# A change to a kernel

A Trainium2 kernel in raw Bass. Each change is traced through the code before it is run; then its result is given, and at the end why.

## The inputs

From the reference program:

~~~python
D_MODEL = 1024
BATCH = 1
SEQ = 512
DEPTH = 1
NSA_HEADS = 8
NSA_KV_GROUPS = 2
NSA_HEAD_DIM = 64
CMP_LEN = 32
CMP_STRIDE = 16
CMP_HIDDEN = 256
SEL_BLOCK = 64
SEL_TOPK = 16
WINDOW = 512
MLA_HEADS = 8
MLA_NOPE = 64
MLA_ROPE = 32
MLA_V = 64
MLA_Q_RANK = 384
MLA_KV_RANK = 256
ROPE_THETA = 10000.0
D_FF = 4 * D_MODEL
Q_BLOCK = 128
EPS = 1e-6
FORCE_BONUS = 1000.0
NSA_HG = NSA_HEADS // NSA_KV_GROUPS
NSA_Q_DIM = NSA_HEADS * NSA_HEAD_DIM
NSA_KV_DIM = NSA_KV_GROUPS * NSA_HEAD_DIM
IN_SPLITS = (NSA_Q_DIM, NSA_KV_DIM, NSA_KV_DIM, NSA_KV_DIM, NSA_KV_DIM, NSA_KV_DIM, NSA_KV_DIM,
             3 * NSA_HEADS, MLA_Q_RANK, MLA_KV_RANK, MLA_ROPE, D_MODEL, D_MODEL)
IN_DIM = sum(IN_SPLITS)
MIX_WIDTH = D_MODEL
M_HEADS = 4
M_HEAD_DIM = (MIX_WIDTH // 2) // M_HEADS
M_WIDTH = M_HEADS * M_HEAD_DIM
CONV_WIDTH = 4
CHUNK = 64
D_HEADS = 4
D_HEAD_DIM = (MIX_WIDTH // 2) // (2 * D_HEADS)
D_WIDTH = D_HEADS * 2 * D_HEAD_DIM
P_HEADS = 8
N_KEYS = 128
P_TOPK = 16
def setup_inputs(seed=0):
    out = dict(first_inputs(seed))
    for name, value in second_inputs(seed + 1).items():
        if name != "x":
            out[name + "_2"] = value
    return out
def setup_inputs(seed=0):
    import zlib
    import numpy as np
    out = dict(_drawn_inputs(seed))
    spreads = {}
    factors = {'b_ada': 3.286,
     'g_mix': 4.855,
     'pe_ck': 8.0,
     'w_ck1': 2.669,
     'pe_cv': 6.224,
     'g_cq': 8.0,
     'g_ckv': 8.0,
     'ada_b_2': 3.416,
     'norm1_g_2': 8.0,
     'conv_b_2': 25.184,
     'mlstm_norm_g_2': 8.0,
     'lambda_q1_2': 3.866,
     'lambda_k1_2': 3.61,
     'lambda_q2_2': 4.738,
     'lambda_k2_2': 4.072,
     'diff_norm_g_2': 8.0,
     'norm2_g_2': 8.0,
     'peer_w_query_2': 3.432,
     'peer_sub_keys_2': 3.425,
     'peer_u_2': 3.867,
     'peer_v_2': 3.453,
     'final_g_2': 8.416}
    for name, (base, spread) in spreads.items():
        noise = np.random.default_rng([zlib.crc32(name.encode()), seed]).standard_normal(out[name].shape)
        drawn = base * np.exp(spread * noise) if base else spread * noise
        out[name] = __import__('jax').numpy.asarray(drawn.astype(out[name].dtype))
    for name, factor in factors.items():
        out[name] = (out[name] * factor).astype(out[name].dtype)
    return out
~~~

## The kernel

This version passes the check below. Parts that the changes do not touch are left out, as marked.

~~~python
from contextlib import ExitStack
import numpy as np
import concourse.bass as bass
from concourse import mybir
ALU = mybir.AluOpType
ACT = mybir.ActivationFunctionType
AXX = mybir.AxisListType.X
F32 = mybir.dt.float32
U32 = mybir.dt.uint32
P = 128
D = 1024
S = 512
T = S // P
KD = D // P
FF = 4 * D
EPS = 1e-6
BIG = 1e30
NH, NG, HG, DH = 8, 2, 4, 64
NC = S // 16 - 1
CMP_END0, CMP_STRIDE = 31, 16
MLA_SCALE = 96.0 ** -0.5
NSA_SCALE = 64.0 ** -0.5
MH = 4
PH, PK, NKEY = 8, 16, 128
NEXP = NKEY * NKEY
# ... lines 26 to 42 stand in the diff
    _s = slot_of(_n)
    PREVIOUS[_n] = _seen.get(_s)
    TURN[_n] = 0 if PREVIOUS[_n] is None else TURN[PREVIOUS[_n]] + 1
    _seen[_s] = _n
    PE_BEFORE[_n + 1] = PE_BEFORE[_n] + on_pe(_n)
    DVE_BEFORE[_n + 1] = DVE_BEFORE[_n] + (not on_pe(_n))
MIX_FENCE = 6
STREAM = [
# ... lines 51 to 54 left out
    ("pqa", [(4, 4)] * 4), ("pqb", [(4, 4)] * 4),
]
BLOCK0, MM0, EV0, MM_THROUGH = {}, {}, {}, []
_b = _m = _e = 0
for _name, _blocks in STREAM:
    BLOCK0[_name], MM0[_name], EV0[_name] = _b, _m, _e
# ... lines 61 to 78 left out
NORMS = [("x", 8), ("cq", 3), ("ckv", 2), ("mid", 8), ("fin", 16), ("n2", 8)]
SHIFTED = ["x", "mid", "fin", "n2"]
# ... lines 81 to 85 left out
def build(nc, ap, out):
    with ExitStack() as ctx:
        def sb(name, shape, dt=F32):
            return ctx.enter_context(nc.sbuf_tensor(name, shape, dt))
        def sem(name):
            return ctx.enter_context(nc.semaphore(name))
        PS = ctx.enter_context(nc.psum_tensor("PS", [P, 8, 512], F32))
        ring = [sb(f"ring{i}", [P, BLK]) for i in range(2)]
        xT = sb("xT", [P, KD, S])
        hT = sb("hT", [P, KD, S])
# ... lines 96 to 106 left out
        def area(kib, *dims, parts=P):
            n = int(np.prod(dims))
            o = int(kib * 256)
            assert o + n <= ARENA, (kib, dims)
            a = arena[0:parts, o:o + n]
            if len(dims) == 2:
                return a.rearrange("p (a b) -> p a b", a=dims[0])
            if len(dims) == 3:
                return a.rearrange("p (a b c) -> p a b c", a=dims[0], b=dims[1])
            return a
        def prow(name, a=0, b=None, rows=slice(0, P)):
            w = dict(PARAMS)[name]
            return prm[rows, PCOL[name] + a:PCOL[name] + (w if b is None else b)]
        def const(name, rows=slice(0, P)):
            return cst[rows, CCOL[name]:CCOL[name] + dict(CONSTS)[name]]
# ... lines 122 to 124 left out
        vtok = area(28, T, 256)
        qm = area(72, 8, S)
        km = area(0, 8, S)
        vm = area(64, T, S)
        alibi = area(72, 8, S)
        biasc = area(88, T, 8, NC)
# ... lines 131 to 156 left out
        mv = area(57, T, S)
        dv = area(65, T, S)
        zG = area(73, S)
        grow = area(75, 8, S)
        abc = area(91, 4, S)
        abcm = area(99, 4, S)
        catT = area(0, 8, S)
        pqt = area(0, 16, S)
        skw = area(32, 16, NKEY)
# ... lines 166 to 174 stand in the diff
        eidx = area(112, T, NSLOT).bitcast(U32)
        gate = area(114, T, NSLOT)
        dots = area(116, NSLOT)
        wexp = area(117, T, NSLOT)
        tkv = area(119, 16, PK)
        tki = area(120, 16, PK).bitcast(U32)
        tkf = area(121, 2, PK)
        fpos = area(122, NSLOT).bitcast(U32)
# ... lines 183 to 185 left out
        fval = area(123.5, NSLOT)
# ... lines 187 to 189 left out
        def small(a, n, rows=slice(0, P)):
            return smalls[rows, a:a + n]
# ... lines 192 to 209 left out
        evac = sem("evac")
# ... lines 211 to 219 left out
        stored = sem("stored")
# ... lines 221 to 233 left out
        def fence(eng, name):
            k = fences[name] = fences.get(name, 0) + 1
            eng.drain().then_inc(stage_done, 1)
            eng.wait_ge(stage_done, 3 * k)
        def tile(i):
            return slice(i * P, (i + 1) * P)
        def bank(b, n=512, rows=slice(0, P)):
            return PS[rows, b, 0:n]
        def block_arrived(pe, n):
            pe.wait_ge(w_loaded[n % 2], 16 * (n // 2 + 1))
        def norm_act(act, name, src, n, dst=None, shift=None, ready=None, second=None):
            b, k = NORM0[name]
            i = 0
            for c in range(n):
                if ready is not None:
                    ready(c)
                for gain in (1.0,) if second is None else (1.0, second(c)):
# ... lines 251 to 255 left out
            m = P if second is None else 2 * P
            act.activation(stat[:, 0:m], stat[:, 0:m], ACT.Sqrt).then_inc(nrm_rt, 1)
            if shift is not None:
# ... lines 259 to 286 left out
        def normed(pe, name, c):
            pe.wait_ge(nrm_sh, KD * SHIFTED.index(name) + c + 1)
        def norm_inverse(dve, name, n):
# ... lines 290 to 293 left out
            dve.tensor_scalar(stat[:, 0:P], bank(7, P), 1.0 / (n * P), EPS, ALU.mult, ALU.add).then_inc(nrm_ms, 1)
# ... lines 295 to 334 left out
        def ada_bias(dve, own, dst, n0, n1, bias):
            dve.wait_ge(ada_taken, n1)
# ... lines 337 to 339 left out
        def chunk_pe(pe, name, j, lhs, rhs, dst=None, n=512, pre=None):
            if EV0[name] + j >= 2:
                pe.wait_ge(evac, EV0[name] + j - 1)
            o = bank(j % 2, n) if dst is None else dst
            for a, (l, r) in enumerate(zip(lhs, rhs)):
                if pre is not None:
                    pre(a)
                ins = pe.matmul(o, l, r, start=(a == 0), stop=(a == len(lhs) - 1))
            ins.then_inc(mm_done, 1)
        def layer_pe(pe, name, nblk, kc, act_in, pre=None, after=None):
# ... lines 350 to 359 left out
        def layer_pe_loop(pe, name, nblk, kc, act_in, n=512, pre=None):
            per = BLK // kc // P
            with pe.Fori(0, nblk // 2) as i:
                for s in range(2):
                    pe.wait_ge(w_loaded[s], i * 16 + 16 * (BLOCK0[name] // 2 + 1))
                    w = ring[s][:, :].rearrange("p (k m) -> p k m", k=kc)
                    for m in range(per):
                        j = s * per + m
                        pe.wait_ge(evac, i * (2 * per) + EV0[name] + j - 1)
# ... lines 369 to 374 left out
        class Attention:
# ... lines 376 to 429 left out
            def act(self, act):
                U = self.units
                for u in range(len(U) + 10):
                    if u - 9 in self.last and self.out_act is not None:
                        t = U[u - 9]["tile"]
                        act.wait_ge(self.tok_turned, t + 1)
                        act.activation(self.out_act[:, :, tile(t)], bank(2 + u % 2).rearrange("p (c t) -> p c t", c=4),
                                       ACT.Copy).then_inc(self.tok_out, 1)
# ... lines 438 to 447 left out
                    if 0 <= v < len(U):
# ... lines 449 to 452 left out
                        act.activation(self.probT[0:r, v % 3, 0:n], PS[0:r, 2 + v % 2, 0:n], ACT.Copy).then_inc(self.copied, 1)
# ... lines 454 to 489 left out
        class Pairs:
# ... lines 491 to 532 left out
            def act(self, act):
                U = self.pairs
                for u in range(len(U) + 5):
# ... lines 536 to 540 left out
                    if 0 <= v < len(U):
                        for i, unit in enumerate(U[v]["units"]):
# ... lines 543 to 546 left out
                            act.activation(self.probT[0:r, 2 * (v % 2) + i, 0:n], PS[0:r, 4 + i, 0:n], ACT.Copy).then_inc(self.copied, 1)
# ... lines 548 to 569 left out
        def pair_unit(t, q, k, bias, scale, v, o, gain, probT, opens, closes):
# ... lines 571 to 576 left out
            return dict(
# ... lines 578 to 585 left out
                values=lambda b: [(o, v(kb), probT[:, b, tile(kb)], opens and kb == 0, closes and kb == t) for kb in range(t + 1)])
        def nsa_pairs():
            U = []
            for t in range(T):
                def compressed(g, t=t):
# ... lines 591 to 610 left out
                    return dict(
# ... lines 612 to 616 left out
                        values=lambda b: [(PS[g * DH:(g + 1) * DH, 6, tile(a)], vcm[0:NC, g * DH:(g + 1) * DH],
                                           probN[0:NC, b, tile(a)], a == 0, False) for a in range(HG)])
                U.append(dict(tile=t, units=[compressed(g) for g in range(NG)]))
                for br in range(2):
                    for c in range(HG):
                        def head(g, br=br, c=c, t=t):
                            rows = slice(g * DH, (g + 1) * DH)
# ... lines 624 to 631 left out
        def mla_pairs():
            U = []
            for t in range(T):
                for c in range(HG):
                    def head(g, c=c, t=t):
# ... lines 637 to 642 left out
        def softmax_unit(t, q, k, bias, scale, v, o, rsum, probT):
            n = (t + 1) * P
            return dict(
# ... lines 646 to 652 left out
                values=lambda b: [(o, [(probT[:, b, tile(kb)], v(kb)) for kb in range(t + 1)])])
# ... lines 654 to 665 left out
        def mlstm_units():
            U = []
            for t in range(T):
                for h in range(MH):
# ... lines 670 to 676 left out
                    U.append(dict(
# ... lines 678 to 684 left out
                        values=lambda b, h=h, t=t: [(PS[:, 4, tile(h)],
# ... lines 686 to 695 left out
        def head_ms(dve, own, att):
            own(dve.tensor_tensor(otmp, otok, otok, ALU.mult))
            own(dve.tensor_reduce(ss4[:, 0:4], heads(otmp, MH), AXX, ALU.add))
            dve.tensor_scalar(ss4[:, 0:4], ss4[:, 0:4], 1.0 / P, EPS, ALU.mult, ALU.add).then_inc(att.ms_ready, 1)
# ... lines 700 to 730 left out
        def dif_out(dve, own, t, b):
            return dve.tensor_scalar(catT[:, MH:2 * MH, tile(t)], bank(b).rearrange("p (c t) -> p c t", c=4),
# ... lines 733 to 735 left out
        def gab_pe(pe, u):
# ... lines 737 to 740 left out
            if part == 0:
                if j % 4 == 0:
                    block_arrived(pe, g)
                if j > 0:
                    pe.wait_ge(evac, EV0["gab"] + j)
            w = ring[g % 2][:, :].rearrange("p (k m) -> p k m", k=KD)
            for k in range(4 * part, 4 * part + 4):
                ins = pe.matmul(bank(7), w[:, k, tile(j % 4)], hT[:, k, :], start=(k == 0), stop=(k == KD - 1))
            if part == 1:
                ins.then_inc(mm_done, 1)
        def gab_dve(dve, u):
            j = u // 2 - 1
            if 0 <= j < 16 and u % 2 == 0:
                dve.wait_ge(mm_done, MM0["gab"] + j + 1)
                dve.tensor_copy(gT[:, j, :], bank(7)).then_inc(evac, 1)
        def on_pe_part(pe, u):
# ... lines 757 to 759 left out
            if part == 0:
                if j == 0:
                    block_arrived(pe, BLOCK0["on"])
                else:
                    pe.wait_ge(evac, EV0["on"] + j)
            w = ring[BLOCK0["on"] % 2][:, :].rearrange("p (k m) -> p k m", k=4)
            for k in range(2 * part, 2 * part + 2):
                ins = pe.matmul(bank(7), w[:, k, tile(j)], onT[:, k, :], start=(k == 0), stop=(k == 3))
            if part == 1:
                ins.then_inc(mm_done, 1)
        def on_dve_part(dve, u):
            j = u // 2 - 1
            if 0 <= j < 8 and u % 2 == 0:
# ... lines 773 to 775 left out
                dve.tensor_tensor(gT[:, j, :], gT[:, j, :], bank(7), ALU.mult).then_inc(evac, 1)
        def in2b_pe(pe, u):
# ... lines 778 to 781 left out
            if part == 0:
                if j % 4 == 0:
                    block_arrived(pe, g)
                if j >= 2:
                    pe.wait_ge(evac, EV0["in2b"] + j - 1)
            w = ring[g % 2][:, :].rearrange("p (k m) -> p k m", k=KD)
            for k in range(4 * part, 4 * part + 4):
                lhs, rhs = (w[:, k, tile(j % 4)], hT[:, k, :]) if j < 8 else (hT[:, k, tile(j - 8)], w[:, k, :])
                ins = pe.matmul(bank(5 + j % 2), lhs, rhs, start=(k == 0), stop=(k == KD - 1))
            if part == 1:
                ins.then_inc(mm_done, 1)
        def in2b_dve(dve, u):
            j = u // 2 - 1
            if 0 <= j < 12 and u % 2 == 0:
                dve.wait_ge(mm_done, MM0["in2b"] + j + 1)
                dve.tensor_copy(dqk[:, j, :] if j < 8 else dv[:, j - 8, :], bank(5 + j % 2)).then_inc(evac, 1)
        def half_layer(name, banks, per, kc, act_in, take):
            def on_pe(pe, u):
# ... lines 800 to 803 left out
                if k == 0:
                    if j % per == 0:
                        block_arrived(pe, g)
                    if j >= 2:
                        pe.wait_ge(evac, EV0[name] + j - 1)
                w = ring[g % 2][:, :].rearrange("p (k m) -> p k m", k=kc)
                ins = pe.matmul(bank(banks + j % 2), w[:, k, tile(j % per)], act_in[:, k, :], start=(k == 0), stop=(k == 3))
                if k == 3:
                    ins.then_inc(mm_done, 1)
            def on_dve(dve, u):
                j = u // 4 - 1
                if 0 <= j < 8 and u % 4 == 0:
                    dve.wait_ge(mm_done, MM0[name] + j + 1)
                    take(dve, j, bank(banks + j % 2)).then_inc(evac, 1)
            return on_pe, on_dve
        def take_out2(dve, j, products):
            return dve.scalar_tensor_tensor(out=xT[:, j, :], in0=products, scalar=modc2[:, 16 + j:17 + j],
                                            in1=xT[:, j, :], op0=ALU.mult, op1=ALU.add)
# ... lines 822 to 832 left out
        sk_loaded, sk_done = sem("subkeys_loaded"), sem("subkey_scores")
        dot_ok, gate_ok, wexp_ok, diag_ok = sem("dots"), sem("gates"), sem("expert_weights"), sem("diagonals")
        v_dve, v_pe = sem("values_added_dve"), sem("values_added_pe")
        x_turned = sem("x_turned")
        gr_act = sem("gate_rows_act")
        gr_pe = sem("gate_rows_pe")
        lam_s, lam_e = sem("lam_sums"), sem("lam_exps")
        silu_c = sem("silu_c")
# ... lines 841 to 847 stand in the diff
        block = ctx.enter_context(nc.Block())
        @block.sync
        def _(sp):
            sp.wait_ge(ada_first[3], 16)
            for n in range(NBLK):
                if n >= 2:
                    sp.wait_ge(mm_done, MM_THROUGH[n - 2])
                src = n if n < BLOCK0["pqb"] else n - 4
# ... lines 856 to 862 stand in the diff
            pe.wait_ge(ready, 1)
            ada_take(pe, 0)
            norm_pe(pe, "x", KD)
            ada_take(pe, 1)
            ada_take(pe, 2)
            pe.wait_ge(cst_loaded, 16)
# ... lines 869 to 871 left out
            for n in range(4):
                g = BLOCK0[name] + n
                block_arrived(pe, g)
                w = ring[g % 2][:, :].rearrange("p (k m) -> p k m", k=KD)
                for m in range(4 if n < 3 else 2):
                    chunk_pe(pe, name, 4 * n + m, [w[:, k, tile(m)] for k in range(KD)], [hT[:, k, :] for k in range(KD)],
                             pre=(lambda k: normed(pe, "x", k)) if n == m == 0 else None)
                    if 4 * n + m >= 6:
                        ada_take(pe, 4 + 4 * n + m - 6)
            for t in range(T):
                chunk_pe(pe, name, 14 + t, [hT[:, k, tile(t)] for k in range(KD)],
# ... lines 883 to 888 left out
                if t == 2:
                    pe.wait_ge(g_sig, 1)
                    for q in range(T):
# ... lines 892 to 895 left out
            for r in range(2):
                n = BLOCK0["ck"] + r
                block_arrived(pe, n)
                w = ring[n % 2][:, :].rearrange("p (l m) -> p l m", l=16)
# ... lines 900 to 925 left out
            w = ring[BLOCK0["uq"] % 2][:, 0:3 * D].rearrange("p (k m) -> p k m", k=3)
            for h in range(NH):
                chunk_pe(pe, "uq", h, [w[:, k, tile(h)] for k in range(3)], [cqT[:, k, :] for k in range(3)])
            block_arrived(pe, BLOCK0["ukv"])
            w = ring[BLOCK0["ukv"] % 2][:, 0:2 * D].rearrange("p (k m) -> p k m", k=2)
            for c in range(4):
                chunk_pe(pe, "uq", 8 + c, [w[:, k, tile(c)] for k in range(2)], [ckvT[:, k, :] for k in range(2)])
            for t in range(T):
                chunk_pe(pe, "uq", 12 + t, [ckvT[:, k, tile(t)] for k in range(2)], [w[:, k, 512:1024] for k in range(2)])
# ... lines 935 to 938 left out
            w = ring[BLOCK0["om"] % 2][:, :].rearrange("p (k m) -> p k m", k=4)
            for m in range(8):
                chunk_pe(pe, "on", 8 + m, [w[:, k, tile(m)] for k in range(4)], [omT[:, k, :] for k in range(4)])
            layer_pe(pe, "out1", 2, KD, lambda k: yT[:, k, :], pre=lambda k: pe.wait_ge(y_tmp, k + 1),
# ... lines 943 to 946 left out
            layer_pe_loop(pe, "fc1", 8, KD, lambda k: hT[:, k, :], pre=lambda k: normed(pe, "mid", k))
            fence(pe, "pe")
            def after_fc2(j):
                norm_after(pe, "fin", j)
                for n in {3: range(12, 16), 6: range(16, 20)}.get(j, ()):
# ... lines 952 to 962 left out
            for n in range(5):
                g = BLOCK0[name] + n
                block_arrived(pe, g)
                w = ring[g % 2][:, :].rearrange("p (k m) -> p k m", k=KD)
                for m in range(1 if n == 2 else 4):
                    j = 4 * n + m - (3 if n > 2 else 0)
                    if n == 3:
                        chunk_pe(pe, name, j, [hT[:, k, tile(m)] for k in range(KD)], [w[:, k, :] for k in range(KD)])
                    else:
                        chunk_pe(pe, name, j, [w[:, k, tile(m)] for k in range(KD)], [hT[:, k, :] for k in range(KD)],
                                 pre=(lambda k: normed(pe, "fin", k)) if j == 0 else None)
# ... lines 974 to 979 left out
                    if j == 15:
                        pe.wait_ge(gr_act, 3)
                        for t in range(T):
# ... lines 983 to 988 left out
            dif.pe(pe)
            fence(pe, "pe")
            for j in range(8):
                w = ring[(BLOCK0["out2"] + j // 4) % 2][:, :].rearrange("p (k m) -> p k m", k=KD)
                chunk_pe(pe, "out2", 8 + j, [w[:, k, tile(j % 4)] for k in range(4, KD)], [catT[:, k, :] for k in range(4, KD)])
                norm_after(pe, "n2", j)
# ... lines 995 to 1002 stand in the diff
                return pe.matmul(o, pqt[:, c, tile(t)], skw[:, c, :], start=True, stop=True)
            def turn(src, t, half, b):
# ... lines 1005 to 1031 stand in the diff
            ins.then_inc(g2_pe, 1)
            def scores_of(t):
                pe.wait_ge(pk_ev, PH - 1 + t)
                for c in range(16):
                    ins = sub_scores(t, c)
                ins.then_inc(sk_done, 1)
            def values(n0, n1):
                for n in range(n0, n1):
                    if not on_pe(n):
                        continue
                    t, k = n // NSLOT, PE_BEFORE[n]
# ... lines 1043 to 1049 stand in the diff
                        ins = pe.matmul(bank(6 + b), diag[:, k % NDIAG, :], rows[slot_of(n)][:, D + b * 512:D + (b + 1) * 512],
                                        start=opens, stop=closes)
                    ins.then_inc(v_pe, 1)
            scores_of(1)
            for j in range(16):
                g = BLOCK0["pqb"] + j // 4
                if j % 4 == 0:
                    block_arrived(pe, g)
                w = ring[g % 2][:, :].rearrange("p (k m) -> p k m", k=KD)
# ... lines 1059 to 1085 stand in the diff
            act.dma_start(prm[:, :], ap["params"]).then_inc(prm_loaded, 16)
            act.wait_ge(prm_loaded, 16)
            act.activation(scl[:, 8:16], prow("c2"), ACT.Silu).then_inc(silu_c, 1)
            act.wait_ge(ada_first[0], 16)
            act.dma_start(xT[:, :, :], ap["xT"]).then_inc(x_loaded, 16)
            act.dma_start(cst[:, :], ap["consts"]).then_inc(cst_loaded, 16)
            act.wait_ge(x_loaded, 16)
            norm_act(act, "x", lambda c: xT[:, c, :], KD, lambda c: hT[:, c, :], lambda c: modc[:, c:c + 1])
# ... lines 1094 to 1097 left out
            for j in range(18):
                act.wait_ge(mm_done, MM0[n] + j + 1)
                if j < 14:
                    act.activation(zT[:, j, :], bank(j % 2), ACT.Copy).then_inc(evac, 1)
                else:
                    act.activation(vtok[:, j - 14, :], bank(j % 2, 256), ACT.Copy).then_inc(evac, 1)
# ... lines 1104 to 1110 left out
                if j == 16:
                    act.wait_ge(g_turn, 1)
                    act.activation(gtok, PS[:, 6, 0:96], ACT.Copy)
# ... lines 1114 to 1131 left out
            norm_act(act, "mid", lambda c: xT[:, c, :], KD, lambda c: hT[:, c, :], lambda c: modc[:, 24 + c:25 + c],
                     ready=lambda c: act.wait_ge(evac, EV0["out1"] + c + 1))
            with act.Fori(0, 4) as i:
                for j in range(8):
                    act.wait_ge(evac, i * 8 + (EV0["fc1"] + j + 1))
# ... lines 1137 to 1139 left out
            norm_act(act, "fin", lambda c: xT[:, c, :], KD, lambda c: hT[:, c, :], lambda c: modc2[:, c:c + 1],
                     ready=lambda c: act.wait_ge(evac, EV0["fc2"] + c + 1), second=lambda c: prow("g_final", c, c + 1))
            n = "in2a"
            for j in range(17):
                act.wait_ge(mm_done, MM0[n] + j + 1)
                if j < 8:
                    ins = act.activation(uT[:, j, 3:S + 3], bank(j % 2), ACT.Copy)
                elif j == 8:
                    ins = act.activation(zG, bank(j % 2), ACT.Copy)
                elif j < 13:
                    ins = act.activation(mv[:, j - 9, :], bank(j % 2), ACT.Copy)
                else:
                    ins = act.activation(mo[:, j - 13, :], bank(j % 2), ACT.Sigmoid)
                ins.then_inc(evac, 1)
# ... lines 1154 to 1161 left out
                if j == 12:
                    act.wait_ge(gr, 1)
                    act.activation(grow[0:4, 6, :], grow[0:4, 5, :], ACT.Copy, scale=-1.0).then_inc(gr_act, 1)
# ... lines 1165 to 1167 left out
                if j == 15:
                    act.wait_ge(gr_pe, 1)
                    act.activation(abc, PS[:, 2:6, :], ACT.Copy).then_inc(gr_act, 1)
                    act.wait_ge(gr_pe, 2)
                    act.activation(tok8, PS[:, 6, 0:32], ACT.Copy)
            fence(act, "act")
            mls.act(act)
            fence(act, "act")
# ... lines 1176 to 1189 stand in the diff
                act.activation(gate[:, t, s16], gate[:, t, s16], ACT.Exp, accum_out=gsum[:, 0, head % PH:head % PH + 1])\
                   .then_inc(pk_ex, 1)
            def copy_scores(t):
                act.wait_ge(sk_done, PH + t)
                act.wait_ge(pk_top, t)
                act.activation(sc.rearrange("p (a b c) n -> p b a (c n)", a=2, b=4),
                               PS[:, 2:6, :].rearrange("p b (a n) -> p b a n", a=2), ACT.Copy).then_inc(pk_ev, 1)
            def weights(n0, n1):
                for n in range(n0, n1):
                    t, e = n // NSLOT, n % NSLOT
                    if n % PK == 0:
                        act.wait_ge(gate_ok, n // PK + 1)
                    act.wait_ge(dot_ok, n + 1)
                    own(act.activation(dots[:, e:e + 1], dots[:, e:e + 1], ACT.Gelu))
                    act.activation(wexp[:, t, e:e + 1], dots[:, e:e + 1], ACT.Copy, scale=gate[:, t, e:e + 1]).then_inc(wexp_ok, 1)
                    if on_pe(n):
                        k = PE_BEFORE[n]
                        act.wait_ge(wexp_ok, n + 1)
                        if k >= NDIAG:
                            act.wait_ge(v_pe, k + 1 - NDIAG)
                        act.activation(diag[:, k % NDIAG, :], ident, ACT.Copy, scale=wexp[:, t, e:e + 1]).then_inc(diag_ok, 1)
                    if n % PK == EXP_AT and n // PK + 2 < NHEAD:
                        gate_exps(n // PK + 2)
                    if e == 5 * PK + 8 and 0 <= t < T - 1:
                        copy_scores(t + 1)
# ... lines 1215 to 1239 stand in the diff
                act.wait_ge(mm_done, MM0["pqb"] + j + 1)
                act.activation(pqt[:, j, 256:512], bank(j % 2, 256), ACT.Copy).then_inc(evac, 1)
                weights(PQB_PICK[j], PQB_PICK[j + 1])
            weights(PQB_PICK[16], NPICK)
            act.wait_ge(fin_ms, T)
            act.activation(ssf[:, 0:1], ssf[:, 0:1], ACT.Sqrt).then_inc(fin_rt, 1)
        @block.vector
        def _(dve):
# ... lines 1248 to 1253 left out
            own(dve.scalar_tensor_tensor(out=scl[:, 0:8], in0=modc[:, 8:16], scalar=1.0, in1=prow("g_mix"),
                                         op0=ALU.add, op1=ALU.mult))
# ... lines 1256 to 1258 left out
            norm_apply(dve, "x", lambda c: xT[:, c, :], KD, lambda c: hT[:, c, :], lambda c: scl[:, c:c + 1])
# ... lines 1260 to 1262 left out
            dve.wait_ge(evac, EV0["in1"] + 8)
# ... lines 1264 to 1288 left out
            def rotate(src, dst):
                own(dve.tensor_tensor(rt[rope_k, 0, :], src[rope_k, :], const("rope", rope_k), ALU.mult))
                own(dve.tensor_tensor(rt[rope_k, 1, :], src[rope_s, :], const("rope", rope_s), ALU.mult))
                return dve.tensor_tensor(dst, rt[rope_k, 0, :], rt[rope_k, 1, :], ALU.add)
            own(rotate(zT[:, 13, :], km[rope_k, 0, :]))
            own(dve.tensor_copy(km[rope_k, 1:8, :], km[rope_k, 0:1, :].to_broadcast([32, 7, S])))
            for j in range(16):
                dve.wait_ge(mm_done, MM0["uq"] + j + 1)
                b = bank(j % 2)
# ... lines 1298 to 1305 left out
                ins.then_inc(evac, 1)
# ... lines 1307 to 1309 left out
            for j in range(8, 16):
# ... lines 1311 to 1313 left out
                dve.tensor_tensor(ytmp[:, j % 2, :], gT[:, j, :], bank(j % 2), ALU.mult).then_inc(evac, 1)
                dve.wait_ge(evac, EV0["on"] + j + 1)
                dve.tensor_tensor(yT[:, j - 8, :], gT[:, j - 8, :], ytmp[:, j % 2, :], ALU.add).then_inc(y_tmp, 1)
            def residual(name, mod, gcol, before=None, done=0):
                for j in range(8):
                    if before is not None:
                        before(j)
                    dve.wait_ge(mm_done, MM0[name] + done + j + 1)
                    dve.scalar_tensor_tensor(out=xT[:, j, :], in0=bank(j % 2), scalar=mod[:, gcol + j:gcol + j + 1],
                                             in1=xT[:, j, :], op0=ALU.mult, op1=ALU.add).then_inc(evac, 1)
            residual("out1", modc, 16)
            own(dve.scalar_tensor_tensor(out=scl[:, 0:8], in0=modc[:, 32:40], scalar=1.0, in1=prow("g_mlp"),
                                         op0=ALU.add, op1=ALU.mult))
            norm_dve(dve, "mid", lambda c: xT[:, c, :], KD, lambda c: hT[:, c, :], lambda c: scl[:, c:c + 1])
# ... lines 1328 to 1330 left out
            with dve.Fori(0, 4) as i:
                for j in range(8):
                    dve.wait_ge(mm_done, i * 8 + (MM0["fc1"] + j + 1))
                    dve.wait_ge(fc_sq, i * 8 + (j + 1))
                    dve.tensor_scalar(rbuf[:, j % 2, :], bank(j % 2), 0.0, None, ALU.max).then_inc(evac, 1)
# ... lines 1336 to 1342 left out
            own(dve.scalar_tensor_tensor(out=scl[:, 0:8], in0=modc2[:, 8:16], scalar=1.0, in1=prow("n1g"),
                                         op0=ALU.add, op1=ALU.mult))
# ... lines 1345 to 1348 left out
            own.mark(dve.tensor_scalar(stat[:, P:2 * P], bank(7, P), EPS / D, EPS * EPS, ALU.mult, ALU.add))
            own(dve.tensor_scalar(stat[:, 0:P], bank(7, P), 1.0 / D, EPS, ALU.mult, ALU.add))
            dve.scalar_tensor_tensor(out=stat[:, P:2 * P], in0=PS[:, 7, P:2 * P], scalar=1.0 / D, in1=stat[:, P:2 * P],
                                     op0=ALU.mult, op1=ALU.add).then_inc(nrm_ms, 1)
# ... lines 1353 to 1361 left out
            for c in range(KD):
                dve.scalar_tensor_tensor(out=xT[:, c, :], in0=xT[:, c, :], scalar=prow("g_final", c, c + 1), in1=bank(3),
# ... lines 1364 to 1366 left out
            for c in range(8):
                dve.wait_ge(evac, EV0["in2a"] + c + 1)
                for j in range(4):
# ... lines 1370 to 1373 left out
                    else:
                        ins = dve.scalar_tensor_tensor(out=qk2[:, c, :], in0=src, scalar=wj, in1=qk2[:, c, :],
                                                       op0=ALU.mult, op1=ALU.add)
# ... lines 1377 to 1379 left out
            dve.wait_ge(evac, EV0["in2a"] + 9)
            f = slice(32, 36)
            own(dve.tensor_scalar(grow[f, 0, :], zG[f, :], prow("gb_f", rows=f), None, ALU.add))
# ... lines 1383 to 1389 left out
            own(dve.tensor_tensor_scan(grow[r4, 2, :], grow[r4, 1, :], grow[r4, 0, :], 0.0, ALU.mult, ALU.add))
            own(dve.scalar_tensor_tensor(out=grow[r4, 4, :], in0=zG[r4, :], scalar=prow("gb_i", rows=r4), in1=grow[r4, 2, :],
                                         op0=ALU.add, op1=ALU.subtract))
            own(dve.memset(grow[r4, 1, :], 0.0))
            own(dve.tensor_tensor_scan(grow[r4, 5, :], grow[r4, 4, :], grow[r4, 1, :], 0.0, ALU.max, ALU.add))
            dve.tensor_tensor(grow[r4, 3, :], grow[r4, 2, :], grow[r4, 5, :], ALU.add).then_inc(gr, 1)
            for a in range(2):
                own(dve.tensor_tensor_reduce(otmp[:, 0:64], prow("lam", 128 * a, 128 * a + 64), prow("lam", 128 * a + 64, 128 * a + 128),
                                             1.0, 0.0, ALU.mult, ALU.add, lamc[:, a:a + 1]))
# ... lines 1399 to 1401 left out
            own(dve.tensor_scalar(lamc[:, 4:5], lamc[:, 6:7], 0.2, None, ALU.add))
            dve.wait_ge(gr_act, 4)
            for h in range(MH):
                own(dve.tensor_tensor(abcm[:, h, :].rearrange("p (t s) -> p t s", t=T), abc[:, h, :].rearrange("p (t s) -> p t s", t=T),
                                      mask[:, 3 * P:].unsqueeze(1).to_broadcast([P, T, P]), ALU.add))
# ... lines 1407 to 1412 left out
            own(dve.scalar_tensor_tensor(out=scl[:, 0:8], in0=modc2[:, 32:40], scalar=1.0, in1=prow("n2g"),
                                         op0=ALU.add, op1=ALU.mult))
            norm_dve(dve, "n2", lambda c: xT[:, c, :], KD, lambda c: hT[:, c, :], lambda c: scl[:, c:c + 1])
# ... lines 1416 to 1441 left out
            def pick_pairs(t, h):
                own(dve.tensor_tensor(cand.rearrange("p (a b) -> p a b", a=PK),
                                      tkv[:, 2 * h, :].unsqueeze(2).to_broadcast([P, PK, PK]),
                                      tkv[:, 2 * h + 1, :].unsqueeze(1).to_broadcast([P, PK, PK]), ALU.add))
# ... lines 1446 to 1449 left out
            def pick_experts(t, h):
# ... lines 1451 to 1458 left out
                own(dve.tensor_reduce(selv, oneh, AXX, ALU.add))
                own(dve.scalar_tensor_tensor(out=exf, in0=selv[:, 0, :], scalar=float(NKEY), in1=selv[:, 1, :],
                                             op0=ALU.mult, op1=ALU.add))
# ... lines 1462 to 1466 left out
                own(dve.reciprocal(gsum[:, 1, h:h + 1], gsum[:, 0, h:h + 1]))
                dve.tensor_scalar(gate[:, t, s16], gate[:, t, s16], gsum[:, 1, h:h + 1], None, ALU.mult).then_inc(gate_ok, 1)
            def pick(head, piece):
                (pick_keys, pick_pairs, pick_experts, pick_gates)[piece](head // PH, head % PH)
            def dot(n):
                t, e = n // NSLOT, n % NSLOT
# ... lines 1473 to 1483 stand in the diff
                        dve.wait_ge(stored, 16 * (t - 1))
                    dve.tensor_scalar(a, v, wexp[:, t, e:e + 1], None, ALU.mult).then_inc(v_dve, 1)
                else:
                    dve.wait_ge(v_dve, k)
# ... lines 1488 to 1494 stand in the diff
                    dve.wait_ge(v_pe, PE_BEFORE[(t + 1) * NSLOT])
                    dve.tensor_tensor(h0, h0, PS[:, 6:8, :], ALU.add).then_inc(v_taken, 1)
                if step == 1:
                    dve.wait_ge(v_taken, t + 1)
                    own(dve.tensor_tensor(h0, h0, g2row[:, :, :], ALU.mult))
                if step == 2:
                    dve.wait_ge(x_turned, t + 1)
                    dve.tensor_tensor(h0, h0, PS[:, 0:2, :], ALU.add).then_inc(x_taken, 1)
                if step == 3:
                    dve.wait_ge(x_taken, t + 1)
                    own(dve.tensor_tensor_reduce(fsq, a, a, 1.0, 0.0, ALU.mult, ALU.add, ssf[:, 1:2]))
# ... lines 1506 to 1519 stand in the diff
                while done < min(n + 1 - lag_of(n), NPICK):
# ... lines 1521 to 1528 stand in the diff
                if t > 0 and e in LAST_AT:
                    last(t - 1, LAST_AT.index(e))
            for n in range(done, NPICK):
                if not on_pe(n):
                    value(n)
            for step in range(5):
                last(T - 1, step)
        @block.gpsimd
        def _(pool):
# ... lines 1538 to 1545 left out
            for n in range(NPICK):
                t, e, j = n // NSLOT, n % NSLOT, slot_of(n)
                if n % PK == 0:
                    pool.wait_ge(experts_ok, n // PK + 1)
                if n == EARLY + 4:
                    pool.wait_ge(mm_done, MM0["pqb"] + 16)
                m = PREVIOUS[n]
                if m is not None and on_pe(m):
                    pool.wait_ge(v_pe, PE_BEFORE[m] + 1)
                elif m is not None:
                    pool.wait_ge(v_dve, DVE_BEFORE[m] + 1)
                pool.indirect_dma_start(rows[j], None, ap["peer_uv"],
                                        bass.IndirectOffsetOnAxis(ap=eidx[:, t, e:e + 1], axis=0)).then_inc(landed[j], 16)
def lay_out(inp):
# ... lines 1560 to 1575 left out
    q, kc, vc, ks, vs, kw, vw, zg, qd, kvd, kr, ga, gb = np.split(
        wi, np.cumsum([512, 128, 128, 128, 128, 128, 128, 24, 384, 256, 32, D]).tolist(), axis=1)
    qch = [q[:, h * DH:(h + 1) * DH] for c in range(HG) for h in (c, HG + c)]
    in1 = np.concatenate(qch + [ks, kw, kc, vc, qd, kvd, zg, np.zeros((D, 40), f32), kr, swap(kr), vs, vw], axis=1)
# ... lines 1580 to 1586 left out
    gates = np.concatenate([mi, np.zeros((D, 28), f32), mf, np.zeros((D, 476), f32)], axis=1)
# ... lines 1588 to 1599 left out
    def cols(v):
        return v.reshape(-1, P).T
    def rows(v, at):
# ... lines 1603 to 1606 left out
    params = dict(
# ... lines 1608 to 1612 left out
        pek=w["pe_ck"].reshape(16, P).T, pev=w["pe_cv"].reshape(16, P).T,
        gb_i=rows(w["mlstm_gate_b_2"][:4], 0), gb_f=rows(w["mlstm_gate_b_2"][4:], 32),
        g_final=cols(w["g_final"]), lam=np.broadcast_to(lam, (P, 256)))
    return {
        "wstream": np.stack(stream), "ada": np.stack(ada), "params": np.concatenate([params[n] for n, _ in PARAMS], axis=1),
        "xT": w["x"].T.reshape(KD, P, S).transpose(1, 0, 2), "fgrow": np.broadcast_to(w["final_g_2"], (P, D)),
        "subkeys": keys.reshape(P, 16, NKEY), "peer_uv": np.concatenate([w["peer_u_2"], w["peer_v_2"]], axis=1),
    }
def shape_tables():
# ... lines 1622 to 1627 left out
    t = np.arange(T)[None, :, None] * P + p[:, :, None]
# ... lines 1629 to 1653 left out
~~~

## The check

Each version is built for the chip and then run in the instruction-level simulator with its race detector on. The run must end, and the outputs must be finite and agree with the reference within bounds. A version can fail by a data race, a semaphore race, a deadlock, NaN or inf, wrong values, a read of memory that it has not written, or a refusal by the build. The simulator fills memory that was never written with NaN and refuses most reads of bytes that still belong to an earlier tile. The race detector takes semaphore waits and drains, with what follows from them, as order. Queue order serves between TensorE's matmuls and transposes, except in the row-tile case below; on another engine it does not order a compute instruction's write after an earlier compute instruction's read, whatever the distance. It also counts as data races, when nothing orders them, two engines on one PSUM bank and 32-partition quadrant, reads included; two matmuls from different row tiles of one tiling mode into one bank and quadrant; and two Pool instructions in which different Q7 cores both read or both write the same 16 partitions, the cores being counted from each operand's start partition. A wait on an engine's compute instruction covers its earlier compute instructions. Most reads of SBUF or PSUM bytes last written under another tensor's name are refused, padding included.

## Change 1, to the kernel above

~~~diff
--- before.py
+++ after.py
@@ -26,17 +26,20 @@
 NSLOT = PH * PK
 NHEAD = T * PH
 NPICK = T * NSLOT
-EARLY = 32
+EARLY = 36
 NDIAG = 4
 BLK = 4096
 def slot_of(n):
-    return n % 4 if n < EARLY else n % 8
+    return n % 6 if n < EARLY else (0, 1, 2, 3, 6, 7, 8, 9)[(n - EARLY) % 8]
 def lag_of(n):
-    return 1 if n < EARLY else 3
+    return 2 if n < EARLY else 3
 def on_pe(n):
-    return n >= 16 and n % 2 == 1
+    return n >= EARLY and n % 2 == 1
 TURN, PE_BEFORE, DVE_BEFORE = [0] * NPICK, [0] * (NPICK + 1), [0] * (NPICK + 1)
-PQB_PICK = [10 + 5 * j // 4 for j in range(17)]
+PQA_PICK = [0] * 6 + [1 + 13 * j // 10 for j in range(11)]
+PQB_PICK = [14 + 5 * j // 4 for j in range(17)]
+def scores_after(j):
+    return {1: 0, 3: 1}.get(j, j // 2 - 1 if j >= 6 and j % 2 == 0 else None)
 EXP_AT, ROOT_AT, LAST_AT = 10, 14, (3, 6, 8, 10, 16)
 PREVIOUS, _seen = [None] * NPICK, {}
 for _n in range(NPICK):
@@ -166,9 +169,9 @@
         sc = area(40, 16, NKEY)
         cand = area(48, PK * PK)
         oneh = area(54, 2, PK, PK)
-        h2tok = area(56, 2, D)
-        rows = [area(64 + 8 * j, 2 * D) for j in range(4)] + [ring[j // 2][:, (j % 2) * 2 * D:(j % 2 + 1) * 2 * D] for j in range(4)]
-        acc = area(96, 2, D)
+        h2tok = [area(56, D), area(96, D)]
+        rows = [area(64 + 8 * j, 2 * D) for j in range(6)] + [ring[j // 2][:, (j % 2) * 2 * D:(j % 2 + 1) * 2 * D] for j in range(4)]
+        acc = [area(60, D), area(100, D)]
         fsq = area(104, D)
         diag = area(49.5, NDIAG, P)
         fgrow = area(108, D)
@@ -841,7 +844,8 @@
         tt_pe, tt_ev = sem("token_turned"), sem("token_copied")
         pk_ev, pk_top = sem("peer_scores_copied"), sem("peer_scores_used")
         pk_mx, pk_ex = sem("peer_gate_max"), sem("peer_gate_exp")
-        landed = [sem(f"landed{j}") for j in range(8)]
+        landed = [sem(f"landed{j}") for j in range(10)]
+        fg_loaded = sem("final_gain_loaded")
         experts_ok, v_taken, x_taken = sem("experts_ok"), sem("values_taken"), sem("x_taken")
         fin_ms, fin_rt, fin_ok = (sem(n) for n in ("final_ms", "final_root", "final_ready"))
         g2_pe, g2_ev = sem("g2_pe"), sem("g2_ev")
@@ -856,7 +860,7 @@
                 sp.dma_start(ring[n % 2][:, :], ap["wstream"][src]).then_inc(w_loaded[n % 2], 16)
             for t in range(T):
                 sp.wait_ge(fin_ok, t + 1)
-                sp.dma_start(out[t * P:(t + 1) * P, :], acc[:, t % 2, :]).then_inc(stored, 16)
+                sp.dma_start(out[t * P:(t + 1) * P, :], acc[t % 2]).then_inc(stored, 16)
             sp.wait_ge(stored, 16 * T)
         @block.tensor
         def _(pe):
@@ -995,8 +999,6 @@
             norm_after(pe, "n2", 8)
             norm_after(pe, "n2", 9)
             norm_spread_pe(pe, "n2")
-            normed(pe, "n2", KD - 1)
-            pe.wait_ge(sk_loaded, 16)
             def sub_scores(t, c):
                 h = c // 2
                 o = PS[:, 2 + h % 4, tile(2 * (h // 4) + c % 2)]
@@ -1005,27 +1007,26 @@
                 for c in range(4):
                     ins = pe.transpose(PS[:, b, tile(c)], src[:, 4 * half + c, tile(t)], ident)
                 return ins
-            def turn_h2(b):
-                if b >= 2:
-                    pe.wait_ge(tt_ev, b - 1)
-                turn(hT, b // 2, b % 2, 6 + b % 2).then_inc(tt_pe, 1)
-            turn_h2(0)
-            turn_h2(1)
-            for j in range(20):
+            for j in range(17):
                 n, m = j // 4, j % 4
                 if j < 16:
                     g = BLOCK0["pqa"] + n
                     if m == 0:
                         block_arrived(pe, g)
                         w = ring[g % 2][:, :].rearrange("p (k m) -> p k m", k=KD)
-                    chunk_pe(pe, "pqa", j, [w[:, k, tile(m)] for k in range(KD)], [hT[:, k, 0:256] for k in range(KD)], n=256)
-                if 3 <= j < 19 and j % 2 == 1:
-                    pe.wait_ge(evac, EV0["pqa"] + j - 1)
-                    sub_scores(0, j - 3)
-                    sub_scores(0, j - 2).then_inc(sk_done, 1)
-            turn_h2(2)
-            turn_h2(3)
-            pe.wait_ge(tt_ev, 4)
+                    chunk_pe(pe, "pqa", j, [w[:, k, tile(m)] for k in range(KD)], [hT[:, k, 0:256] for k in range(KD)], n=256,
+                             pre=(lambda k: normed(pe, "n2", k)) if j == 0 else None)
+                if j == 1:
+                    pe.wait_ge(sk_loaded, 16)
+                h = scores_after(j)
+                if h is not None:
+                    pe.wait_ge(evac, EV0["pqa"] + 2 * h + 2)
+                    sub_scores(0, 2 * h)
+                    sub_scores(0, 2 * h + 1).then_inc(sk_done, 1)
+                if j == 1:
+                    for half in range(2):
+                        turn(hT, 0, half, 6 + half).then_inc(tt_pe, 1)
+            pe.wait_ge(tt_ev, 2)
             for k in range(KD):
                 ins = pe.matmul(PS[:, 6 + k // 4, tile(k % 4)], modc2[:, 40 + k:41 + k].to_broadcast([P, P]), ident,
                                 start=True, stop=True)
@@ -1043,7 +1044,7 @@
                     pe.wait_ge(diag_ok, k + 1)
                     opens, closes = k == PE_BEFORE[t * NSLOT], k + 1 == PE_BEFORE[(t + 1) * NSLOT]
                     if opens and t == 0:
-                        pe.wait_ge(g2_ev, 17)
+                        pe.wait_ge(g2_ev, 1)
                     if opens and t > 0:
                         pe.wait_ge(v_taken, t)
                     for b in range(2):
@@ -1059,27 +1060,24 @@
                 chunk_pe(pe, "pqb", j, [w[:, k, tile(j % 4)] for k in range(KD)], [hT[:, k, 256:512] for k in range(KD)], n=256)
                 values(PQB_PICK[j], PQB_PICK[j + 1])
             pe.wait_ge(evac, EV0["pqb"] + 16)
-            for half in range(2):
-                ins = turn(xT, 0, half, half)
-            ins.then_inc(x_turned, 1)
             for t in range(T):
                 n0, n1 = max(t * NSLOT, PQB_PICK[16]), (t + 1) * NSLOT
-                values(n0, n0 + 32)
+                values(n0, t * NSLOT + 36)
                 if t > 0:
                     pe.wait_ge(x_taken, t)
-                    if t + 1 < T:
-                        for half in range(2):
-                            ins = turn(hT, t + 1, half, half)
-                        ins.then_inc(tt_pe, 1)
-                        values(n0 + 32, n0 + 40)
-                        pe.wait_ge(tt_ev, 4 + t)
+                if t + 1 < T:
                     for half in range(2):
-                        ins = turn(xT, t, half, half)
-                    ins.then_inc(x_turned, 1)
-                values(n0 + (40 if 0 < t < T - 1 else 32), n0 + 48)
+                        ins = turn(hT, t + 1, half, half)
+                    ins.then_inc(tt_pe, 1)
+                    values(t * NSLOT + 36, t * NSLOT + 44)
+                    pe.wait_ge(tt_ev, 3 + t)
+                for half in range(2):
+                    ins = turn(xT, t, half, half)
+                ins.then_inc(x_turned, 1)
+                values(t * NSLOT + (44 if t + 1 < T else 36), t * NSLOT + 48)
                 if 0 < t < T - 1:
                     scores_of(t + 1)
-                values(n0 + 48, n1)
+                values(t * NSLOT + 48, n1)
         @block.scalar
         def _(act):
             own = Own(act, act_own)
@@ -1176,14 +1174,11 @@
             dif.act(act)
             fence(act, "act")
             act.dma_start(skw, ap["subkeys"]).then_inc(sk_loaded, 16)
-            act.dma_start(fgrow, ap["fgrow"]).then_inc(g2_ev, 16)
             norm_act(act, "n2", lambda c: xT[:, c, :], KD, lambda c: hT[:, c, :], lambda c: modc2[:, 24 + c:25 + c],
                      ready=lambda c: act.wait_ge(evac, EV0["out2"] + 8 + c + 1))
             def copy_h2(b):
                 act.wait_ge(tt_pe, b + 1)
-                act.activation(h2tok[:, b // 2, (b % 2) * 512:(b % 2 + 1) * 512], bank(6 + b % 2), ACT.Copy).then_inc(tt_ev, 1)
-            copy_h2(0)
-            copy_h2(1)
+                act.activation(h2tok[0][:, b * 512:(b + 1) * 512], bank(6 + b), ACT.Copy).then_inc(tt_ev, 1)
             def gate_exps(head):
                 t, s16 = head // PH, slice(PK * (head % PH), PK * (head % PH) + PK)
                 act.wait_ge(pk_mx, head + 1)
@@ -1215,25 +1210,31 @@
                     if t > 0 and e == ROOT_AT:
                         act.wait_ge(fin_ms, t)
                         act.activation(ssf[:, 0:1], ssf[:, 0:1], ACT.Sqrt).then_inc(fin_rt, 1)
-                    if 0 < t < T - 1 and e == 36:
-                        act.wait_ge(tt_pe, 4 + t)
-                        act.activation(h2tok[:, (t + 1) % 2, :].rearrange("p (a n) -> p a n", a=2), PS[:, 0:2, :],
+                    if t < T - 1 and e == 40:
+                        act.wait_ge(tt_pe, 3 + t)
+                        if t == 0:
+                            act.wait_ge(v_dve, DVE_BEFORE[EARLY])
+                            act.dma_start(fgrow, ap["fgrow"]).then_inc(fg_loaded, 16)
+                        act.activation(h2tok[(t + 1) % 2].rearrange("p (a n) -> p a n", a=2), PS[:, 0:2, :],
                                        ACT.Copy).then_inc(tt_ev, 1)
-            for j in range(20):
+            for j in range(17):
                 if j < 16:
                     act.wait_ge(mm_done, MM0["pqa"] + j + 1)
                     act.activation(pqt[:, j, 0:256], bank(j % 2, 256), ACT.Copy).then_inc(evac, 1)
-                if j >= 4 and j % 2 == 0:
-                    h = (j - 4) // 2
+                h = scores_after(j)
+                if h is not None:
                     act.wait_ge(sk_done, h + 1)
                     act.activation(sc[:, 2 * h:2 * h + 2, :].rearrange("p a n -> p (a n)"),
                                    PS[:, 2 + h % 4, (h // 4) * 256:(h // 4 + 1) * 256], ACT.Copy).then_inc(pk_ev, 1)
-                if j in (7, 10):
-                    gate_exps((j - 7) // 3)
-                if j >= 10:
-                    weights(j - 10, j - 9)
-            copy_h2(2)
-            copy_h2(3)
+                if j == 1:
+                    copy_h2(0)
+                    copy_h2(1)
+                if j == 4:
+                    gate_exps(0)
+                if j >= 6:
+                    weights(PQA_PICK[j - 1], PQA_PICK[j])
+                if j == 9:
+                    gate_exps(1)
             act.wait_ge(g2_pe, 1)
             act.activation(g2row[:, :, :], PS[:, 6:8, :], ACT.Copy).then_inc(g2_ev, 1)
             for j in range(16):
@@ -1473,11 +1474,11 @@
                 u = rows[slot_of(n)][:, 0:D]
                 dve.wait_ge(landed[slot_of(n)], 16 * (TURN[n] + 1))
                 if e == 0:
-                    dve.wait_ge(tt_ev, (2, 4, 5, 6)[t])
-                dve.tensor_tensor_reduce(u, u, h2tok[:, t % 2, :], 1.0, 0.0, ALU.mult, ALU.add, dots[:, e:e + 1]).then_inc(dot_ok, 1)
+                    dve.wait_ge(tt_ev, 2 + t)
+                dve.tensor_tensor_reduce(u, u, h2tok[t % 2], 1.0, 0.0, ALU.mult, ALU.add, dots[:, e:e + 1]).then_inc(dot_ok, 1)
             def value(n):
                 t, e = n // NSLOT, n % NSLOT
-                k, v, a = DVE_BEFORE[n], rows[slot_of(n)][:, D:2 * D], acc[:, t % 2, :]
+                k, v, a = DVE_BEFORE[n], rows[slot_of(n)][:, D:2 * D], acc[t % 2]
                 dve.wait_ge(wexp_ok, n + 1)
                 if k == DVE_BEFORE[t * NSLOT]:
                     if t >= 2:
@@ -1488,7 +1489,7 @@
                     dve.scalar_tensor_tensor(out=a, in0=v, scalar=wexp[:, t, e:e + 1], in1=a, op0=ALU.mult, op1=ALU.add)\
                        .then_inc(v_dve, 1)
             def last(t, step):
-                a = acc[:, t % 2, :]
+                a = acc[t % 2]
                 h0 = a.rearrange("p (a n) -> p a n", a=2)
                 if step == 0:
                     dve.wait_ge(v_dve, DVE_BEFORE[(t + 1) * NSLOT])
@@ -1506,14 +1507,13 @@
                     dve.tensor_scalar(ssf[:, 0:1], ssf[:, 1:2], 1.0 / D, EPS, ALU.mult, ALU.add).then_inc(fin_ms, 1)
                 if step == 4:
                     dve.wait_ge(fin_rt, t + 1)
+                    if t == 0:
+                        dve.wait_ge(fg_loaded, 16)
                     own(dve.reciprocal(ssf[:, 2:3], ssf[:, 0:1]))
                     dve.scalar_tensor_tensor(out=a, in0=a, scalar=ssf[:, 2:3], in1=fgrow, op0=ALU.mult, op1=ALU.mult)\
                        .then_inc(fin_ok, 1)
-            for head in range(2):
-                for piece in (0, 1, 2):
-                    pick(head, piece)
-                if head == 0:
-                    pick(0, 3)
+            for head, piece in ((0, 0), (0, 1), (0, 2), (1, 0), (0, 3)):
+                pick(head, piece)
             done = 0
             for n in range(NPICK):
                 dot(n)
@@ -1521,8 +1521,8 @@
                     if not on_pe(done):
                         value(done)
                     done += 1
-                if n == 3:
-                    pick(1, 3)
+                if n in (1, 3, 5):
+                    pick(1, (n + 1) // 2)
                 if n % 4 == 1 and n // PK + 2 < NHEAD:
                     pick(n // PK + 2, n % PK // 4)
                 t, e = n // NSLOT, n % NSLOT
~~~

### Trace

1. The diff in order.
- Constants: `EARLY` 32→36, `slot_of` mod 6 and then an eight-entry table, lag 1→2, `on_pe` from 36, new `PQA_PICK` and `scores_after`, `PQB_PICK` from 14.
- Areas: `h2tok` at 56 and 96 KiB, `acc` at 60 and 100, six arena `rows`.
- Semaphores: ten `landed`, new `fg_loaded`, `g2_ev` without the DMA.
- TensorE: n2 and subkey waits move, the pqa loop is 17 long, token turns move.
- ScalarE: fgrow load moves, copies and gate work move. VectorE: new waits, picks reordered.

2. Slots. n<36 uses 0..5; n=36..39 uses 0..3; n=40..43 uses 6..9, the ring. The pool waits `MM0["pqb"] + 16` at `EARLY + 4` = 40, exactly the first ring slot. n=6 reuses slot 0 and waits v_dve 1; n=36 has PREVIOUS 30 and waits v_dve 31; n=44 has PREVIOUS 36. Ring slots start at TURN 0, matching `16 * (TURN[n] + 1)`. The indexing is consistent.

3. Bytes. rows[0..5] cover 64..112 KiB. rows[4] is 96..104, over h2tok[1] (96..100) and acc[1] (100..104). rows[5] is 104..112, over fsq (104..108) and fgrow (108..112). `eidx` at 112 is not reached. The last users are picks 34 (slot 4) and 35 (slot 5).

4. Can h2tok[1] or the fgrow DMA land on live rows? ScalarE, at t=0, e=40, runs `act.wait_ge(v_dve, DVE_BEFORE[EARLY])` = 36 before both. No pick below 36 is on TensorE, so 36 means value(35) finished, with dot(34), dot(35) and their landings before it. acc[1] is first written by value(128), which waits wexp_ok 129 from ScalarE, after that same wait. fsq is written in `last(0, 3)`, behind its x_taken wait. Each overlap has an order.

5. Can that wait hang? VectorE runs value(35) after dot(38), since 38+1-3 = 36. dot(38) uses slot 2, and its load waits v_dve 33. value(35) needs wexp_ok 36, already given. Pick(4,0) at n=33 needs peer score head 4, copied in pqa. Nothing here needs ScalarE beyond 40.

6. pqa start. `scores_after` gives 1→0, 3→1, 6→2, 8→3, up to 16→7. TensorE waits evac +2, +4, +6 and finally +16; each chunk is evacuated by ScalarE before it waits the matching `sk_done`. Head 4 reuses bank 2 at j=10 after evac +10, and ScalarE copied head 0 at j=1, before that increment. The other bank reuses follow the same spacing.

7. The removed `normed(pe, "n2", KD - 1)`: chunk 0 now waits each k up to 7 through `pre`, so the turns and sub_scores at j=1 follow all eight. `sk_loaded` is waited at j=1 before head 0. Chunk 0 uses bank 0, the form already used for mid and fin. Banks 6 and 7 are written by the turns after the shifts, so the norm's readers of bank 7 are done.

8. First picks. VectorE does (0,0), (0,1), (0,2), (1,0), (0,3). (1,0) needs head 1 scores, from ScalarE j=3. (0,3) needs pk_ex 1, from `gate_exps(0)` at j=4, whose maximum comes from earlier pieces. After dot(1) come (1,1) and (2,0); head 2 scores are copied at j=6 before `weights(0, 1)`. `PQA_PICK` from index 6 is 1,2,3,4,6,7,8,10,11,12,14. At j=9 `weights(3, 4)` needs dot(3), then `gate_exps(1)` needs head 1's maximum, available after dot(1). Before dot(3) only value(0) is due, and after it value(1), needing wexp_ok 2. After dot(5), (1,3) waits pk_ex 2, available. `weights(4, 6)` needs only dot_ok 6. No cycle appears.

9. Middle of the early part. `gate_exps(2)` follows weight 10 at j=14; VectorE needs it at n=13, after dot(10). The last PQA value 14 equals the first PQB value, and PQB ends at 34, below 40, so the pqb phase needs no ring load. TensorE has no value below 37.

10. Does pick_keys(2) between pairs(1) and experts(1) overwrite scratch? `tkf` is 2×16, one head wide, while tkv, tki, fpos are wider. Where tkf is written is in left-out lines. cand is visibly written in pick_pairs and (2,1) comes after (1,2). This remains a possibility that the printed lines do not settle.

11. Token turns. tt_pe: 1, 2 in pqa, then 3, 4, 5. tt_ev is alike; dot waits 2, 3, 4, 5. TensorE t=0: values(34,36) do nothing, turn(hT,1) writes banks 0 and 1 after evac pqb +16, then values(36,44). ScalarE at 40 waits tt_pe 3, already issued, then frees picks 41 and 43. TensorE waits tt_ev 3 before turn(xT,0), so banks 0 and 1 have no overlap with ScalarE's read. For t=1, x_taken 1 comes at e=8, below TensorE's 36. For t=3 the ranges are 384..420, 420..432, 432..512, without gap or overlap. h2tok[0] is rewritten at n=168, after dot_ok 169, so tile 0's dots are past.

12. Gains. The first TensorE pick 37 has k=0, opens, and waits g2_ev 1, the copy of banks 6 and 7. VectorE's g2row read follows v_pe. fgrow is read in `last(0, 4)` after fg_loaded 16, and its DMA is issued by ScalarE at pick 40, long before VectorE reaches n=144. As the Trainium skill's DMA page says, only the full 16 means the data landed, and that is the count waited.

13. scores_of(2) waits pk_ev 9, from copy_scores(1) at pick 88. scores_of(1) waits 8, all eight copies. Three more semaphores are created.

14. Weighing. The riskiest access is the fgrow DMA and the h2tok[1] copy over rows[4] and rows[5]; `act.wait_ge(v_dve, DVE_BEFORE[EARLY])` closes it. Counts and waits match on every traced trip. The remaining doubt is the interleaving of pick_keys(2) with head 1's scratch, which would give wrong values. The forecast is that the version passes.

Verdict before the run: it passes the check (chance of passing: 80 in 100).

### Result

The version passed the check. It also gave the right result on a Trainium2 chip.

## Why change 1 passed

A near version deadlocked:

~~~text
DeadlockException: Deadlock detected!
simulate(): machine quiescent with 13 timeline(s) still parked — deadlock:
  Core 0: ACT waits for PE, PE waits for ACT.
  The program has branches, so an instruction said to be still to come may never run.
  Core 0: ACT is stuck at I-6100 (Activation, kernel.py:1240): g2_pe (Sem219) is 0 and must be >= 1. PE I-3659 (Matmult, kernel.py:1032) would add 1, but comes 11 instructions after I-3648, where PE is stuck.
  Core 0: PE is stuck at I-3648 (EventSemaphore, just after kernel.py:1005): token_copied (Sem197) is 2 and must be >= 4. ACT I-6252 (Activation, kernel.py:1219) would add 1, but comes 80 instructions after I-6100
~~~

From that version to this one:

~~~diff
--- before.py
+++ after.py
@@ -1028,5 +1028,4 @@
                         turn(hT, 0, half, 6 + half).then_inc(tt_pe, 1)
             pe.wait_ge(tt_ev, 2)
-            for k in range(KD):            pe.wait_ge(tt_ev, 4)
             for k in range(KD):
                 ins = pe.matmul(PS[:, 6 + k // 4, tile(k % 4)], modc2[:, 40 + k:41 + k].to_broadcast([P, P]), ident,
~~~

The deciding place is the gain spread after the pqa loop. TensorE overwrites banks 6 and 7 with the `modc2` matmuls, so both token copies must have read them, and `pe.wait_ge(tt_ev, 2)` states exactly that. ScalarE makes those two increments by `copy_h2(0)` and `copy_h2(1)` at j == 1, after the two turns that TensorE issues at its own j == 1. The change removed `turn_h2(2)`, `turn_h2(3)`, `copy_h2(2)` and `copy_h2(3)`, so 2 is all that exists there. The third increment now comes in `weights` at pick 40, behind `act.wait_ge(g2_pe, 1)`.

The near version put `pe.wait_ge(tt_ev, 4)` in front of the matmuls. Its message shows the cycle: PE is stuck with token_copied at 2, needing 4, while ACT is stuck with g2_pe at 0. PE's increment of g2_pe comes 11 instructions after its wait, and ACT's next token_copied increment 80 instructions after its own. The rule comes from the code and the message: a wait may ask only for increments that do not themselves depend on what follows it.

The other large risk, the fgrow load and the `h2tok[1]` copy over `rows[4]` and `rows[5]`, is closed by `act.wait_ge(v_dve, DVE_BEFORE[EARLY])`, which is 36.

The trace in hindsight. Step 4 decided most: it ordered the reuse of 96 to 112 KiB by v_dve 36. Step 11 counted tt_pe and tt_ev correctly (two in pqa, then 3, 4 and 5), but no step tested `pe.wait_ge(tt_ev, 2)` before the gain matmuls, behind which the near version also waited for 4. Step 10 left the scratch of `pick_keys` open because its writes are in left-out lines; the pass settles that doubt for this check. Steps 7 and 8 also lean on left-out lines, for the norm's last reads of bank 7 and for where the gate maximum is incremented.

To carry over. When turns and copies move to a later phase, recount each remaining wait on their semaphore against the increments that can happen before it, and check that none of those sits behind something the waiting engine has yet to issue.
